# mLSTM row broadcasts on the tensor engine widened from 4 contracted rows to all 128 partitions, with the matching zero fills and signalling on the vector engine

A Trainium2 kernel in raw Bass, reviewed for correctness before it was run.

## The reference

~~~python
import jax, jax.numpy as jnp
from jax import lax
import numpy as np
D_MODEL = 1024
BATCH = 1
SEQ = 512
DEPTH = 2
MEM_LEN = 256
N_BRANCH = 4
CHUNK = 64
EPS = 1e-6
MLSTM_HEADS = 4
MLSTM_HD = D_MODEL // (N_BRANCH * MLSTM_HEADS)
MLSTM_W = MLSTM_HEADS * MLSTM_HD
CONV_WIDTH = 4
GLA_HEADS = 4
GLA_DK = D_MODEL // (2 * N_BRANCH * GLA_HEADS)
GLA_DV = D_MODEL // (N_BRANCH * GLA_HEADS)
GLA_QK_W = GLA_HEADS * GLA_DK
GLA_V_W = GLA_HEADS * GLA_DV
GLA_RANK = 16
GLA_TAU = 16.0
S5_GROUP = 16
S5_GROUPS = D_MODEL // (N_BRANCH * S5_GROUP)
S5_W = S5_GROUPS * S5_GROUP
S5_STATE = 64
S5_DT_MIN = 0.001
S5_DT_MAX = 0.1
HGRN_HEADS = 4
HGRN_DK = D_MODEL // (N_BRANCH * HGRN_HEADS)
HGRN_W = HGRN_HEADS * HGRN_DK
XATTN_HEADS = 4
XATTN_HD = D_MODEL // XATTN_HEADS
MLP_HIDDEN = 4 * D_MODEL
MIX_SPLIT_WIDTHS = (
    MLSTM_W, MLSTM_W, MLSTM_W, MLSTM_HEADS, MLSTM_HEADS, MLSTM_W,
    GLA_QK_W, GLA_QK_W, GLA_V_W, GLA_RANK, GLA_V_W,
    S5_W,
    HGRN_W, HGRN_W, HGRN_W, HGRN_W,
    N_BRANCH * D_MODEL,
)
IN_WIDTH = sum(MIX_SPLIT_WIDTHS)
kernel_name = 'hybrid_gated_parallel_mixer_block'
def rmsnorm(x, g):
    xf = x.astype(jnp.float32)
    ms = jnp.mean(xf * xf, axis=-1, keepdims=True)
    return (xf * lax.rsqrt(ms + EPS) * g.astype(jnp.float32)).astype(x.dtype)
def head_rmsnorm(y, g):
    y = y * lax.rsqrt(jnp.mean(y * y, axis=-1, keepdims=True) + EPS)
    return y.reshape(y.shape[0], y.shape[1], -1) * g.astype(jnp.float32)
def causal_depthwise_conv(x, w, b):
    k = w.shape[0]
    y = lax.conv_general_dilated(x, w.astype(x.dtype)[:, None, :], window_strides=(1,),
                                 padding=[(k - 1, 0)], dimension_numbers=('NWC', 'WIO', 'NWC'),
                                 feature_group_count=x.shape[-1])
    return y + b.astype(x.dtype)
def to_chunks(t):
    b, s, h, d = t.shape
    return t.reshape(b, s // CHUNK, CHUNK, h, d).transpose(0, 3, 1, 2, 4)
def from_chunks(t):
    b, h, nc, l, d = t.shape
    return t.transpose(0, 2, 3, 1, 4).reshape(b, nc * l, h, d)
def gate_chunks(t):
    b, s, h = t.shape
    return t.reshape(b, s // CHUNK, CHUNK, h).transpose(0, 3, 1, 2)
def mlstm_chunkwise(q, k, v, i_pre, f_pre):
    bsz, _, nh, dh = q.shape
    qc = to_chunks(q) * (dh ** -0.5)
    kc = to_chunks(k)
    vc = to_chunks(v)
    li = gate_chunks(i_pre)
    lf = jax.nn.log_sigmoid(gate_chunks(f_pre))
    b = jnp.cumsum(lf, axis=-1)
    b_end = b[..., -1]
    a = b_end[..., None] - b + li
    m_loc = jnp.max(a, axis=-1)
    w = jnp.exp(a - m_loc[..., None])
    kv_loc = jnp.einsum('bhcsk,bhcsv,bhcs->bhckv', kc, vc, w)
    n_loc = jnp.einsum('bhcsk,bhcs->bhck', kc, w)
    def step(carry, inp):
        c_st, n_st, m_st = carry
        kv_c, n_c, mloc_c, bend_c = inp
        m_new = jnp.maximum(bend_c + m_st, mloc_c)
        s_old = jnp.exp(bend_c + m_st - m_new)
        s_new = jnp.exp(mloc_c - m_new)
        c_new = s_old[..., None, None] * c_st + s_new[..., None, None] * kv_c
        n_new = s_old[..., None] * n_st + s_new[..., None] * n_c
        return (c_new, n_new, m_new), (c_st, n_st, m_st)
    init = (jnp.zeros((bsz, nh, dh, dh), q.dtype), jnp.zeros((bsz, nh, dh), q.dtype),
            jnp.zeros((bsz, nh), q.dtype))
    xs = (jnp.moveaxis(kv_loc, 2, 0), jnp.moveaxis(n_loc, 2, 0),
          jnp.moveaxis(m_loc, 2, 0), jnp.moveaxis(b_end, 2, 0))
    _, (c_in, n_in, m_in) = lax.scan(step, init, xs)
    c_in = jnp.moveaxis(c_in, 0, 2)
    n_in = jnp.moveaxis(n_in, 0, 2)
    m_in = jnp.moveaxis(m_in, 0, 2)
    causal = jnp.tril(jnp.ones((CHUNK, CHUNK), dtype=bool))
    log_d = jnp.where(causal, b[..., :, None] - b[..., None, :] + li[..., None, :], -jnp.inf)
    inter_log = b + m_in[..., None]
    m_t = jnp.maximum(jnp.max(log_d, axis=-1), inter_log)
    scores = jnp.einsum('bhctk,bhcsk->bhcts', qc, kc) * jnp.exp(log_d - m_t[..., None])
    inter = jnp.exp(inter_log - m_t)
    num = (jnp.einsum('bhcts,bhcsv->bhctv', scores, vc)
           + inter[..., None] * jnp.einsum('bhctk,bhckv->bhctv', qc, c_in))
    den = jnp.sum(scores, axis=-1) + inter * jnp.einsum('bhctk,bhck->bhct', qc, n_in)
    h = num / jnp.maximum(jnp.abs(den), jnp.exp(-m_t))[..., None]
    return from_chunks(h)
def chunk_gated_linear(q, k, v, log_g):
    qc, kc, vc, gc = [jnp.moveaxis(to_chunks(t), 2, 0) for t in (q, k, v, log_g)]
    g_cum = jnp.cumsum(gc, axis=-2)
    causal = jnp.tril(jnp.ones((CHUNK, CHUNK), dtype=bool))
    def step(s_st, inp):
        qb, kb, vb, gb = inp
        g_end = gb[:, :, -1, :]
        o_inter = jnp.einsum('bhtk,bhkv->bhtv', qb * jnp.exp(gb), s_st)
        diff = gb[:, :, :, None, :] - gb[:, :, None, :, :]
        decay = jnp.exp(jnp.where(causal[:, :, None], diff, -jnp.inf))
        att = jnp.einsum('bhtk,bhsk,bhtsk->bhts', qb, kb, decay)
        o = o_inter + jnp.einsum('bhts,bhsv->bhtv', att, vb)
        s_new = (jnp.exp(g_end)[..., None] * s_st
                 + jnp.einsum('bhsk,bhsv->bhkv', kb * jnp.exp(g_end[:, :, None, :] - gb), vb))
        return s_new, o
    nc, bsz, nh, _, dk = qc.shape
    s0 = jnp.zeros((bsz, nh, dk, vc.shape[-1]), q.dtype)
    _, o = lax.scan(step, s0, (qc, kc, vc, g_cum))
    return from_chunks(jnp.moveaxis(o, 0, 2))
def _diag_combine(e1, e2):
    a1, b1 = e1
    a2, b2 = e2
    return a1 * a2, a2 * b1 + b2
def s5_ssm(u, lam_re, lam_im, b_re, b_im, c_re, c_im, d_skip, log_step):
    f32 = jnp.float32
    bsz, s, _ = u.shape
    u = u.astype(f32).reshape(bsz, s, S5_GROUPS, S5_GROUP)
    lam = lax.complex(lam_re.astype(f32), lam_im.astype(f32))
    step = jnp.exp(log_step.astype(f32))[:, None]
    lam_bar = jnp.exp(lam * step)
    b_bar = ((lam_bar - 1.0) / lam)[..., None] * lax.complex(b_re.astype(f32), b_im.astype(f32))
    bu = jnp.einsum('bsgh,gph->bsgp', u.astype(jnp.complex64), b_bar)
    a = jnp.broadcast_to(lam_bar, bu.shape)
    _, state = lax.associative_scan(_diag_combine, (a, bu), axis=1)
    c = lax.complex(c_re.astype(f32), c_im.astype(f32))
    y = jnp.real(jnp.einsum('bsgp,ghp->bsgh', state, c)) + d_skip.astype(f32) * u
    return y.reshape(bsz, s, S5_W)
def hybrid_mixer(h, w_in, m_conv_w, m_conv_b, m_i_bias, m_f_bias, m_norm, gla_w_a2, gla_b_a,
                 gla_norm, s5_lam_re, s5_lam_im, s5_b_re, s5_b_im, s5_c_re, s5_c_im, s5_d,
                 s5_log_step, s5_w_glu, s5_b_glu, hg_lb, hg_norm, w_branch, w_out):
    f32 = jnp.float32
    dt = h.dtype
    bsz, s, _ = h.shape
    split_points = [int(i) for i in np.cumsum(MIX_SPLIT_WIDTHS)[:-1]]
    (m_q, m_k, m_v, m_i, m_f, m_o, g_q, g_k, g_v, g_a, g_r, s_u,
     r_q, r_f, r_i, r_g, gate_cols) = jnp.split(h @ w_in, split_points, axis=-1)
    def heads(t, n):
        return t.astype(f32).reshape(bsz, s, n, -1)
    qk = jax.nn.silu(causal_depthwise_conv(jnp.concatenate([m_q, m_k], axis=-1), m_conv_w, m_conv_b))
    mq, mk = jnp.split(qk, 2, axis=-1)
    hm = mlstm_chunkwise(heads(mq, MLSTM_HEADS), heads(mk, MLSTM_HEADS), heads(m_v, MLSTM_HEADS),
                         (m_i + m_i_bias).astype(f32), (m_f + m_f_bias).astype(f32))
    y_a = jax.nn.sigmoid(m_o.astype(f32)) * head_rmsnorm(hm, m_norm)
    log_a = jax.nn.log_sigmoid((g_a @ gla_w_a2 + gla_b_a).astype(f32)) / GLA_TAU
    og = chunk_gated_linear(heads(g_q, GLA_HEADS) * (GLA_DK ** -0.5), heads(g_k, GLA_HEADS),
                            heads(g_v, GLA_HEADS), heads(log_a, GLA_HEADS))
    y_b = jax.nn.silu(g_r.astype(f32)) * head_rmsnorm(og, gla_norm)
    ys = s5_ssm(s_u, s5_lam_re, s5_lam_im, s5_b_re, s5_b_im, s5_c_re, s5_c_im, s5_d, s5_log_step)
    glu_val, glu_gate = jnp.split(jax.nn.gelu(ys) @ s5_w_glu.astype(f32) + s5_b_glu.astype(f32), 2, axis=-1)
    y_c = glu_val * jax.nn.sigmoid(glu_gate)
    z = r_f.astype(f32)
    log_f = jnp.logaddexp(jnp.log(hg_lb), jnp.log1p(-hg_lb) + jax.nn.log_sigmoid(z))
    k_hg = (1.0 - hg_lb) * jax.nn.sigmoid(-z)
    oh = chunk_gated_linear(heads(jax.nn.silu(r_q), HGRN_HEADS), heads(k_hg, HGRN_HEADS),
                            heads(r_i, HGRN_HEADS), heads(log_f, HGRN_HEADS))
    y_d = jax.nn.silu(r_g.astype(f32)) * head_rmsnorm(oh, hg_norm)
    gates = jax.nn.sigmoid(gate_cols.astype(f32)).reshape(bsz, s, N_BRANCH, D_MODEL)
    branch_outs = (y_a, y_b, y_c, y_d)
    merged = jnp.zeros((bsz, s, D_MODEL), f32)
    for n in range(N_BRANCH):
        merged = merged + gates[:, :, n, :] * (branch_outs[n].astype(dt) @ w_branch[n]).astype(f32)
    return merged.astype(dt) @ w_out
def cross_attention(h, mem_n, w_q, w_kv, w_o):
    bsz, s, _ = h.shape
    q = (h @ w_q).reshape(bsz, s, XATTN_HEADS, XATTN_HD)
    k, v = jnp.split(mem_n @ w_kv, 2, axis=-1)
    k = k.reshape(bsz, -1, XATTN_HEADS, XATTN_HD)
    v = v.reshape(bsz, -1, XATTN_HEADS, XATTN_HD)
    scores = jnp.einsum('bshd,bmhd->bhsm', q, k).astype(jnp.float32) * (XATTN_HD ** -0.5)
    p = jax.nn.softmax(scores, axis=-1).astype(v.dtype)
    o = jnp.einsum('bhsm,bmhd->bshd', p, v).reshape(bsz, s, D_MODEL)
    return o @ w_o
def sq_relu_mlp(h, w1, w2):
    return jnp.square(jax.nn.relu(h @ w1)) @ w2
def setup_inputs(seed: int = 0) -> dict:
    key = jax.random.key(seed)
    ks = iter(jax.random.split(key, 40))
    f32 = jnp.float32
    def nrm(shape, scale):
        return jax.random.normal(next(ks), shape, f32) * scale
    def gain(shape):
        return 1.0 + 0.02 * jax.random.normal(next(ks), shape, f32)
    lam_im = (jnp.pi * jnp.arange(S5_STATE, dtype=f32))[None, None, :] + nrm((DEPTH, S5_GROUPS, S5_STATE), 0.01)
    return {
        'x': nrm((BATCH, SEQ, D_MODEL), 1.0),
        'mem': nrm((BATCH, MEM_LEN, D_MODEL), 1.0),
        'norm_mix': gain((DEPTH, D_MODEL)),
        'w_in': nrm((DEPTH, D_MODEL, IN_WIDTH), D_MODEL ** -0.5),
        'mlstm_conv_w': nrm((DEPTH, CONV_WIDTH, 2 * MLSTM_W), CONV_WIDTH ** -0.5),
        'mlstm_conv_b': nrm((DEPTH, 2 * MLSTM_W), 0.01),
        'mlstm_i_bias': nrm((DEPTH, MLSTM_HEADS), 0.1),
        'mlstm_f_bias': jnp.linspace(3.0, 6.0, MLSTM_HEADS, dtype=f32)[None, :] + nrm((DEPTH, MLSTM_HEADS), 0.01),
        'mlstm_norm': gain((DEPTH, MLSTM_W)),
        'gla_w_a2': nrm((DEPTH, GLA_RANK, GLA_QK_W), GLA_RANK ** -0.5),
        'gla_b_a': nrm((DEPTH, GLA_QK_W), 0.01),
        'gla_norm': gain((DEPTH, GLA_V_W)),
        's5_lam_re': -0.5 + nrm((DEPTH, S5_GROUPS, S5_STATE), 0.01),
        's5_lam_im': lam_im,
        's5_b_re': nrm((DEPTH, S5_GROUPS, S5_STATE, S5_GROUP), (2 * S5_GROUP) ** -0.5),
        's5_b_im': nrm((DEPTH, S5_GROUPS, S5_STATE, S5_GROUP), (2 * S5_GROUP) ** -0.5),
        's5_c_re': nrm((DEPTH, S5_GROUPS, S5_GROUP, S5_STATE), S5_STATE ** -0.5),
        's5_c_im': nrm((DEPTH, S5_GROUPS, S5_GROUP, S5_STATE), S5_STATE ** -0.5),
        's5_d': nrm((DEPTH, S5_GROUPS, S5_GROUP), 1.0),
        's5_log_step': jax.random.uniform(next(ks), (DEPTH, S5_GROUPS), f32,
                                          minval=float(np.log(S5_DT_MIN)), maxval=float(np.log(S5_DT_MAX))),
        's5_w_glu': nrm((DEPTH, S5_W, 2 * S5_W), S5_W ** -0.5),
        's5_b_glu': nrm((DEPTH, 2 * S5_W), 0.01),
        'hgrn_lb_logits': nrm((DEPTH, HGRN_W), 0.1),
        'hgrn_norm': gain((DEPTH, HGRN_W)),
        'w_branch': nrm((DEPTH, N_BRANCH, D_MODEL // N_BRANCH, D_MODEL), (D_MODEL // N_BRANCH) ** -0.5),
        'w_out': nrm((DEPTH, D_MODEL, D_MODEL), D_MODEL ** -0.5),
        'norm_xattn': gain((DEPTH, D_MODEL)),
        'norm_mem': gain((DEPTH, D_MODEL)),
        'xattn_w_q': nrm((DEPTH, D_MODEL, D_MODEL), D_MODEL ** -0.5),
        'xattn_w_kv': nrm((DEPTH, D_MODEL, 2 * D_MODEL), D_MODEL ** -0.5),
        'xattn_w_o': nrm((DEPTH, D_MODEL, D_MODEL), D_MODEL ** -0.5),
        'norm_mlp': gain((DEPTH, D_MODEL)),
        'mlp_w1': nrm((DEPTH, D_MODEL, MLP_HIDDEN), D_MODEL ** -0.5),
        'mlp_w2': nrm((DEPTH, MLP_HIDDEN, D_MODEL), MLP_HIDDEN ** -0.5),
        'norm_final': gain((D_MODEL,)),
    }
def reference(x, mem, norm_mix, w_in, mlstm_conv_w, mlstm_conv_b, mlstm_i_bias, mlstm_f_bias,
              mlstm_norm, gla_w_a2, gla_b_a, gla_norm, s5_lam_re, s5_lam_im, s5_b_re, s5_b_im,
              s5_c_re, s5_c_im, s5_d, s5_log_step, s5_w_glu, s5_b_glu, hgrn_lb_logits, hgrn_norm,
              w_branch, w_out, norm_xattn, norm_mem, xattn_w_q, xattn_w_kv, xattn_w_o, norm_mlp,
              mlp_w1, mlp_w2, norm_final):
    lb_all = jnp.cumsum(jax.nn.softmax(hgrn_lb_logits.astype(jnp.float32), axis=0), axis=0)
    lb_all = lb_all - lb_all[:1]
    for l in range(DEPTH):
        h = rmsnorm(x, norm_mix[l])
        x = x + hybrid_mixer(h, w_in[l], mlstm_conv_w[l], mlstm_conv_b[l], mlstm_i_bias[l],
                             mlstm_f_bias[l], mlstm_norm[l], gla_w_a2[l], gla_b_a[l], gla_norm[l],
                             s5_lam_re[l], s5_lam_im[l], s5_b_re[l], s5_b_im[l], s5_c_re[l],
                             s5_c_im[l], s5_d[l], s5_log_step[l], s5_w_glu[l], s5_b_glu[l],
                             lb_all[l], hgrn_norm[l], w_branch[l], w_out[l])
        h = rmsnorm(x, norm_xattn[l])
        x = x + cross_attention(h, rmsnorm(mem, norm_mem[l]), xattn_w_q[l], xattn_w_kv[l], xattn_w_o[l])
        h = rmsnorm(x, norm_mlp[l])
        x = x + sq_relu_mlp(h, mlp_w1[l], mlp_w2[l])
    return rmsnorm(x, norm_final)
_drawn_inputs = setup_inputs
def setup_inputs(seed=0):
    import zlib
    import numpy as np
    out = dict(_drawn_inputs(seed))
    spreads = {}
    factors = {'mlstm_conv_b': 8.0,
     'mlstm_i_bias': 64.0,
     'mlstm_norm': 7.735,
     'gla_b_a': 8.0,
     'gla_norm': 7.521,
     's5_lam_re': 64.0,
     's5_lam_im': 2.742,
     's5_b_re': 3.905,
     's5_b_im': 3.854,
     's5_c_re': 3.848,
     's5_c_im': 3.852,
     's5_log_step': 2.773,
     's5_b_glu': 8.0,
     'hgrn_lb_logits': 8.0,
     'hgrn_norm': 7.412,
     'norm_xattn': 8.0,
     'norm_mem': 8.0,
     'norm_final': 8.074,
     'norm_mlp': 2.791}
    for name, (base, spread) in spreads.items():
        noise = np.random.default_rng([zlib.crc32(name.encode()), seed]).standard_normal(out[name].shape)
        drawn = base * np.exp(spread * noise) if base else spread * noise
        out[name] = __import__('jax').numpy.asarray(drawn.astype(out[name].dtype))
    for name, factor in factors.items():
        out[name] = (out[name] * factor).astype(out[name].dtype)
    return out
~~~

## The kernel before

This version passed the check below.

Parts that the change does not touch are left out, as marked.

~~~python
from contextlib import ExitStack
import numpy as np
import concourse.bass as bass
from concourse import mybir
F32 = mybir.dt.float32
F32R = mybir.dt.float32r
I32 = mybir.dt.int32
ALU = mybir.AluOpType
ACT = mybir.ActivationFunctionType
P = 128
D = 1024
KC = D // P
SEQ = 512
DEPTH = 2
MEM = 256
CH = 64
NCH = SEQ // CH
TT = SEQ // P
EPS = 1e-6
HD = 64
GDK = 32
RANK = 16
# ... lines 23 to 25 left out
HIDDEN = 4 * D
BW = 256
NEG = -1e30
LOG_SET = "natural_log_exp_and_others"
EXP_SET = "exp_and_others"
PI = float(np.pi)
COL = {}
# ... lines 33 to 38 left out
IN_WIDTH = _at
PROW = {}
# ... lines 41 to 47 left out
NROW = _at
CCOL = {}
_at = 0
for _name, _n in (("ident", 128), ("head_mean", 128), ("mean", 128), ("ones", 64), ("neg", 64), ("reset", 512),
                  ("pair_sel", 256), ("head_sel", 256), ("parity", 2)):
    CCOL[_name] = (_at, _n)
    _at += _n
NCONST = _at
LEVELS = [0, 32, 16, 8, 4, 2, 1]
def shape_constants():
# ... lines 58 to 71 left out
    for h in range(4):
        pair[h, h // 2, 64 * (h % 2):64 * (h % 2) + 64] = 1.0
        head[h, h, :] = 1.0
    put("pair_sel", np.concatenate([pair.reshape(4, 256), np.zeros((28, 256)), pair.reshape(4, 256)]))
    put("head_sel", head.reshape(4, 256))
    put("parity", np.stack([(r // 16) % 2 == 0, (r // 16) % 2 == 1], 1).astype(np.float32))
    m = np.zeros((P, len(LEVELS), CH), np.int32)
# ... lines 79 to 102 left out
BLOCKS = block_order()
BLOCK = {name: n for n, (name, _) in enumerate(BLOCKS)}
UNIT, UNITS = {}, []
# ... lines 106 to 108 left out
NUNIT = len(UNITS)
RING = 9
UW = 2 * BW
LEAD = 5
NARROW = 80
# ... lines 114 to 119 left out
ALL_UNITS = DEPTH * NUNIT
NBLOCK = len(BLOCKS)
INNER = [sum(not is_last(v % NUNIT) for v in range(u + 1)) for u in range(ALL_UNITS)]
COME = [16 * sum(3 if UNITS[v % NUNIT][0] == "narrow" else 1 for v in range(_u % RING, _u + 1, RING)) for _u in range(ALL_UNITS)]
PER_LAYER = dict(
# ... lines 125 to 137 left out
    mlstm_ib_ready=4, mlstm_mex_v=2, mlstm_matt_ready=2, mlstm_mkt_ready=2, mlstm_ms_ready=2, mlstm_mh_ready=2,
    s5_cp_ready=2, s5_xp_ready=2, s5_kk_ready=4, s5_cl_ready=1, s5_x_ready=1, s5_ys_ready=2, s5_poly=2, s5_ge_ready=2,
    attn_base_free=1, mg_ready=8, mg_split_ready=8, attn_mmx=8, attn_mm_ready=8, x_ready=48, sq_used=21,
    attn_mx_ready=4, attn_p_ready=16, attn_osplit_ready=8, up_squared=32, up_ready=32, unscaled_hi=8,
    unscaled_ready=8)
def build(nc, ins, out):
    (x, mem, norm_mix, w_in, mlstm_conv_w, mlstm_conv_b, mlstm_i_bias, mlstm_f_bias, mlstm_norm, gla_w_a2, gla_b_a,
     gla_norm, s5_lam_re, s5_lam_im, s5_b_re, s5_b_im, s5_c_re, s5_c_im, s5_d, s5_log_step, s5_w_glu, s5_b_glu,
     hgrn_lb_logits, hgrn_norm, w_branch, w_out, norm_xattn, norm_mem, xattn_w_q, xattn_w_kv, xattn_w_o, norm_mlp,
     mlp_w1, mlp_w2, norm_final, consts, level_masks) = ins
    mem_scratch = nc.dram_tensor("mem_scratch", (P, KC * MEM), F32, kind="Internal").ap()
    ctx = ExitStack()
    with ctx:
        def sb(name, shape, dt=F32):
            return ctx.enter_context(nc.sbuf_tensor(name, shape, dt))
        X = sb("x_t", [P, KC, SEQ])
        Hhi = sb("h_hi", [P, KC, SEQ], F32R)
        Hlo = sb("h_lo", [P, KC, SEQ], F32R)
        merged_at = nc.sbuf_base
        MG = sb("merged", [P, KC, SEQ])
        MG_R = nc.alloc_sbuf_tensor_at("merged_split", [P, KC, SEQ], F32R, offset=merged_at)
        ring_at = nc.sbuf_base
        WR = sb("w_raw", [P, RING, UW])
        WLo = nc.alloc_sbuf_tensor_at("w_lo", [P, RING, UW], F32R, offset=ring_at)
        WHi = sb("w_hi", [P, RING, UW], F32R)
        work_at = nc.sbuf_base
        YR = sb("work", [P, 8 + 33, 512])
        YS_R = nc.alloc_sbuf_tensor_at("work_split", [P, 8 + 33, 512], F32R, offset=work_at)
        TH = sb("gate_t", [P, 2, SEQ])
        CO = sb("consts_sb", [P, NCONST])
        LM = sb("masks_sb", [P, len(LEVELS), CH], I32)
        PTA = sb("params_all", [P, DEPTH, NROW])
        WA2 = sb("w_a2", [RANK, P])
        BRI = sb("s5_b", [P, 2, S5_TILES, 16])
        CRI = sb("s5_c", [P, 2, 2, 64])
        LP = sb("if_rows", [36, SEQ])
        SM = sb("small", [P, 64])
        R = lambda a, n=1: YR[:, 8 + a:8 + a + n, :]
        flat = lambda ap: ap.rearrange("p a b -> p (a b)")
        Rf = lambda a, n: flat(R(a, n))
        def const(name):
            at, n = CCOL[name]
            return CO[:, at:at + n]
        ident, head_mean, mean_w = const("ident"), const("head_mean"), const("mean")
        ones64, neg_mask, reset = const("ones"), const("neg"), const("reset")
        pair_sel = const("pair_sel").rearrange("p (j m) -> p j m", j=2)
        head_sel = const("head_sel").rearrange("p (h m) -> p h m", h=4)
        parity = const("parity")
        now = [0]
        col = lambda name, n=0, ahead=0: PTA[:, now[0] + ahead, PROW[name] + n:PROW[name] + n + 1]
        colr = lambda name, n, parts: PTA[parts, now[0], PROW[name] + n:PROW[name] + n + 1]
        def of_layer(s, count):
            return s, count + now[0] * PER_LAYER[s.name]
        def psum_set(name):
            n = now[0] * NBLOCK + BLOCK[name]
            return n % 2, n // 2
        def first_unit(name):
            return now[0] * NUNIT + UNIT[name]
        G = [[ctx.enter_context(nc.psum_tensor(f"gemm{s}{b}", [P, 512], F32)) for b in range(2)] for s in range(2)]
        M = [ctx.enter_context(nc.psum_tensor(f"mix{b}", [P, 512], F32)) for b in range(4)]
        def bc(ap, axis, n):
            a = ap.unsqueeze(axis)
            shape = list(a.shape)
            shape[axis] = n
            return a.to_broadcast(shape)
        def sem(name):
            return ctx.enter_context(nc.semaphore(name))
        whole = sem
        p_dma, p_rows, p_vec, p_act, p_pe, p_out = (whole(n) for n in ("pro_loads", "pro_rows", "pro_vector", "pro_scalar", "pro_tensor", "pro_stores"))
        p_x = [whole(f"pro_x_in{t}") for t in range(TT)]
        f_vec, f_act, f_pe = (whole(n) for n in ("fin_vector", "fin_scalar", "fin_tensor"))
        v_chain, a_chain = sem("vector_steps"), sem("scalar_steps")
        raw_in = [sem(f"raw_in{i}") for i in range(RING)]
        split_hi, split_ready, unit_used = sem("split_hi"), sem("split_ready"), sem("unit_used")
        gemm_done = [sem(f"gemm_done{i}") for i in range(2)]
        gemm_free = [sem(f"gemm_free{i}") for i in range(2)]
        params_in = sem("params_in")
        head_sq, head_ms, head_rs = sem("head_squares"), sem("head_means"), sem("head_factors")
        sq_ready, sq_used, ms_done, rstd_ready = sem("sq_ready"), sem("sq_used"), sem("ms_done"), sem("rstd_ready")
        hx_ready, hi_ready, h_ready = sem("hx_ready"), sem("hi_ready"), sem("h_ready")
        u_hi, u_ready = sem("unscaled_hi"), sem("unscaled_ready")
        Uhi, Ulo = YS_R[:, 0:8, :], MG_R
        th_ready, th_used = sem("th_ready"), sem("th_used")
        ga_ready, ga_done = sem("ga_ready"), sem("ga_done")
        y_act, y_hi, y_ready = sem("y_act"), sem("y_hi"), sem("y_ready")
        mg_ready, mghi_ready, mgs_ready = sem("mg_ready"), sem("mghi_ready"), sem("mg_split_ready")
        x_ready = sem("x_ready")
        values_ready = sem("values_ready")
        VALUES_AT = {"hg": 4, "gl": 8, "mlstm": 10}
        class Mixer:
            def __init__(self, pre, tiles, dk, q, k, v, g, gr, e, xx, att, kt, state, o, sq, gscale, oscale, norm):
                self.pre, self.J, self.dk, self.gscale, self.oscale, self.norm = pre, tiles, dk, gscale, oscale, norm
                self.W = tiles * SEQ
                self.Q, self.K, self.Gc = Rf(q, tiles), Rf(k, tiles), Rf(g, tiles)
                self.V = Rf(v, 2).rearrange("p (t c) -> p t c", t=TT)
                self.GR = R(gr, 2)
                self.E = [Rf(e + tiles * i, tiles) for i in range(2)]
# ... lines 235 to 256 left out
        CIN = YR[:, 8:8 + 5, :].rearrange("p a b -> p (a b)")[:, 0:4 * 515].rearrange("p (j t) -> p j t", j=4)
        MV = Rf(5, 2).rearrange("p (t c) -> p t c", t=TT)
        MO = [R(8)[:, 0, :], sb("m_out_gate", [P, SEQ])[:, :]]
        MQK = [R(a)[:, 0, :] for a in (9, 0, 1, 2)]
        MTHG = [R(16 + j)[:, 0, :] for j in range(4)]
        MBD = Rf(14, 4).rearrange("p (h t s) -> p h t s", h=4, t=TT)
        MATT = Rf(18, 2).rearrange("p (b c) -> p b c", b=2)
        MKT = Rf(20, 2).rearrange("p (t j b v) -> p t j b v", t=TT, j=2, b=2)
        MS = [Rf(a, 2)[:, 0:7 * 128].rearrange("p (c v) -> p c v", c=7) for a in (22, 28)]
        MQT, MEM_E = R(10, 2), R(12, 2)
        MDA, MOO, MSQ = R(20, 2), R(18, 2), R(22, 2)
        MC = (HD ** -0.5) / 4.0
        MAW = Rf(32, 1)[:, 0:256].rearrange("p (t c) -> p t c", t=TT)
        MDEC = SM[:, 0:16].rearrange("p (j c) -> p j c", j=2)
        m_names = ("cin_ready", "cv_ready", "mth_ready", "a1", "v1", "aw_done", "rows_out",
                   "ib_done", "ib_ready", "mex_done", "mex_v", "mex_ready", "mqk_done", "matt_ready", "mbd_ready",
                   "mkt_done", "mkt_ready", "mkv_done", "ms_ready", "mo_done", "mh_ready", "stack_ready")
        ms = {n: sem("mlstm_" + n) for n in m_names}
        XP = Rf(0, 8).rearrange("p (r t u c) -> p r u t c", r=2, u=8, t=8)
        CL = Rf(0, 8).rearrange("p (r j t c) -> p r j t c", r=2, j=8, t=8)
        BT = Rf(8, 8).rearrange("p (t r q s) -> p t r q s", t=8, r=2, q=2)
        U4 = YR[:, 5:7, :].rearrange("p a b -> p (a b)").rearrange("p (t q n) -> p t q n", t=8, q=2)
        KTm = Rf(16, 4).rearrange("p (a u c) -> p a u c", a=2, u=8)
        SW = [Rf(20, 1).rearrange("p (t n) -> p t n", t=8), Rf(21, 1).rearrange("p (t n) -> p t n", t=8)]
        TB = [sb(f"s5_phases{n}", [P, 512])[:, :].rearrange("p (t n) -> p t n", t=8) for n in range(2)]
        SZ = [Rf(24, 1), Rf(25, 1)]
        ST = [Rf(28, 1), Rf(29, 1), Rf(30, 1)]
        SX = [Rf(31, 1).rearrange("p (t n) -> p t n", t=8), Rf(32, 1).rearrange("p (t n) -> p t n", t=8)]
        UU = R(26, 2)
        T4 = [Rf(20, 4), Rf(28, 4)]
        GATE_AHEAD = {1: R(10, 2), 2: R(12, 2)}
        WGLU = Rf(8, 2).rearrange("p (k c) -> p k c", k=2)
        YS, GE = R(20, 2), R(22, 2)
        CT = YR[:, 4, :].rearrange("p (r c) -> p r c", r=2)
        PW = sb("s5_pw", [P, 2, 9, 8])
        PS = sb("s5_small", [P, 24, 8])
# ... lines 293 to 299 left out
        MBASE = Rf(28, 4).rearrange("p (k m) -> p k m", k=KC)
        MMhi = YS_R[:, 28:32, :].rearrange("p a b -> p (a b)").rearrange("p (k m) -> p k m", k=KC)
        MMlo = YS_R[:, 32:36, :].rearrange("p a b -> p (a b)").rearrange("p (k m) -> p k m", k=KC)
        MMX = Rf(16, 4).rearrange("p (k m) -> p k m", k=KC)
        KTt = Rf(28, 4).rearrange("p (k m) -> p k m", k=KC)
        VM = YR[:, 0:4, :].rearrange("p a b -> p (a b)").rearrange("p (m c) -> p m c", m=2)
        PB = [Rf(0, 2).rearrange("p (t m) -> p t m", t=TT), Rf(2, 2).rearrange("p (t m) -> p t m", t=TT)]
        PTB = [R(4, 2), R(6, 2)]
        OThi, OTlo = YS_R[:, 16:24, :], YS_R[:, 24:32, :]
        RC, RN = SM[:, 24:28], SM[:, 28:32]
        AST = PS[:, 0:8, :].rearrange("p a b -> p (a b)").rearrange("p (n t) -> p n t", n=4)
# ... lines 311 to 317 left out
        APT = M[2:4]
        up_a, up_v, uphi, uplo = sem("up_relu"), sem("up_squared"), sem("up_hi"), sem("up_ready")
        FB = [G[(DEPTH * NBLOCK - 2) % 2], G[(DEPTH * NBLOCK - 1) % 2], M[0:2], M[2:4]]
        UPX = [TH[:, b, :] for b in range(2)]
        NS = R(32)[:, 0, :]
        MHID = [[YS_R[:, 16 * b + 8 * p:16 * b + 8 * p + 8, :] for p in range(2)] for b in range(2)]
        YB = [[YS_R[:, 4 * b:4 * b + 2, :], YS_R[:, 4 * b + 2:4 * b + 4, :]] for b in range(2)]
        BRANCH_AT = {3: 0, 1: 1, 0: 0, 2: 1}
        BRANCH_NO = {3: 0, 1: 1, 0: 2, 2: 3}
# ... lines 327 to 486 left out
        def _(pe):
            def mm(o, w, a, start=True, stop=True):
                return pe.matmul(o, w, a, start=start, stop=stop, skip_group_check=True)
            def parts(name, hi, lo, kind="fm", n=SEQ, ready=None, ready_at=0):
# ... lines 491 to 494 left out
                for un in range(units):
# ... lines 496 to 500 left out
                    for reg in range(nt):
                        for k in range(kcs):
# ... lines 503 to 529 left out
                            for q, (a, b) in enumerate(ops):
                                i = mm(o, a, b, start=start and q == 0, stop=last and q == 2)
                            if ends:
                                i.then_inc(gemm_done[s], 2 if kind == "narrow" else 1)
# ... lines 534 to 544 left out
            def norm(n):
                pe.wait_ge(*of_layer(sq_used, 7 * n + 7))
                mm(M[3][:, :], mean_w, NS).then_inc(ms_done, 1)
            def norm_tokens(n, bank):
                pe.wait_ge(*of_layer(sq_used, 7 * n + 7))
                for t in range(TT):
                    i = mm(bank[:, t:t + 1], NS[:, t * P:(t + 1) * P], mean_w[:, 0:1])
                return i
            def scores(m, l):
# ... lines 554 to 566 left out
                for h in range(4):
                    rows = slice(m.dk * (h % m.per), m.dk * (h % m.per) + m.dk)
                    base = (h // m.per) * SEQ
                    for c in range(NCH):
                        at_ = m.score_cols(h) + (c // 2) * CH
                        tok = slice(base + c * CH, base + c * CH + CH)
                        i = mm(m.score_bank(l, h)[64 * (c % 2):64 * (c % 2) + 64, at_:at_ + CH], kk[rows, tok], qq[rows, tok])
                i.then_inc(m.lev_done, 1)
            def decayed_keys(m):
# ... lines 576 to 581 left out
            def state_in(m):
                pe.wait_ge(*of_layer(m.kt_ready, m.J))
                pe.wait_ge(*of_layer(values_ready, VALUES_AT[m.pre]))
                for h in range(4):
                    r0 = m.dk * (h % m.per)
                    for c in range(NCH):
                        p0 = 64 * (c % 2)
                        at_ = (h // m.per) * 256 + (c // 2) * HD
                        i = mm(M[2 + c % 2][r0:r0 + m.dk, at_:at_ + HD], m.KT[p0:p0 + 64, c // 2, m.dk * h:m.dk * h + m.dk],
                               m.V[p0:p0 + 64, c // 2, HD * h:HD * h + HD])
                i.then_inc(m.kv_done, 1)
            def outputs(m):
                pe.wait_ge(*of_layer(m.s_ready, 2))
                for j in range(2):
                    for t in range(TT):
                        for a in range(2):
                            part = slice(64 * a, 64 * a + 64)
                            for h in (2 * j, 2 * j + 1):
                                rows = slice(64 * (h % 2), 64 * (h % 2) + 64)
                                at_ = m.slot(h) * 256 + t * CH
                                i = mm(M[2 * a + j][rows, t * CH:(t + 1) * CH], m.V[part, t, HD * h:HD * h + HD], m.att[part, at_:at_ + CH], start=t == 0, stop=False)
                    i.then_inc(m.within, 1)
                for j in range(2):
                    pe.wait_ge(*of_layer(m.within, j + 1))
                    for c in range(1, NCH):
                        for h in (2 * j, 2 * j + 1):
                            rows = slice(64 * (h % 2), 64 * (h % 2) + 64)
                            jt, r0 = h // m.per, m.dk * (h % m.per)
                            at_ = (c // 2) * CH
                            i = mm(M[2 * (c % 2) + j][rows, at_:at_ + CH], m.S[r0:r0 + m.dk, jt, c - 1, :],
                                   m.Q[r0:r0 + m.dk, jt * SEQ + c * CH:jt * SEQ + (c + 1) * CH], start=False, stop=True)
                    i.then_inc(m.o_done, 1)
            def head_norm(n, sq):
                for j in range(2):
                    pe.wait_ge(*of_layer(head_sq, 2 * n + j + 1))
                    mm(M[2 + j][:, :], head_mean, sq[:, j, :]).then_inc(head_ms, 1)
            H = (lambda k: Hhi[:, k, :], lambda k: Hlo[:, k, :])
            def gate_gemm(n, c):
# ... lines 620 to 627 left out
            U = (lambda k: Uhi[:, k, :], lambda k: Ulo[:, k, :])
# ... lines 629 to 645 left out
            XB = lambda k: (M[0], M[1], M[2], M[3], G[1][0], G[1][1], M[0], M[1])[k]
# ... lines 647 to 656 left out
            for L in range(DEPTH):
# ... lines 658 to 688 left out
                pe.wait_ge(*of_layer(params_in, 16 * 5))
                mm(M[2][:, :], WA2[:, :], R(32)[0:RANK, 0, :]).then_inc(ga_done, 1)
                rest(block)
                pe.wait_ge(*of_layer(gl.gate_in, 2))
# ... lines 693 to 708 left out
                rest(block)
                state_in(hg)
                block = parts("m_k", *H)
                some(block, 2)
                outputs(hg)
                some(block, 1)
                head_norm(0, hg.SQ)
                rest(block)
                scores(gl, 0)
                block = parts("m_v", *H, kind="tm")
                some(block, 3)
                scores(gl, 1)
                rest(block)
                block = parts("m_o", *H)
                some(block, 2)
                scores(gl, 2)
                rest(block)
                branch_gemm(3, 0)
                scores(gl, 3)
                block = gate_parts(3, 1)
                some(block, 3)
                scores(gl, 4)
                rest(block)
                branch_gemm(3, 1)
                block = gate_parts(3, 2)
                some(block, 1)
                scores(gl, 5)
                rest(block)
                scores(gl, 6)
                branch_gemm(3, 2)
                block = gate_parts(3, 3)
                decayed_keys(gl)
                some(block, 1)
                state_in(gl)
                rest(block)
                branch_gemm(3, 3)
                outputs(gl)
                block = parts("s_u", *H)
                some(block, 1)
                head_norm(1, gl.SQ)
                rest(block)
                gate_gemm(1, 0)
                pe.wait_ge(*of_layer(ms["stack_ready"], 1))
                for t in range(TT):
                    i = pe.transpose(M[0][:, t * 64:(t + 1) * 64], R(23)[0:64, 0, t * P:(t + 1) * P], ident[0:64, 0:64])
                i.then_inc(ms["aw_done"], 1)
                pe.wait_ge(*of_layer(head_rs, 8))
                for j in range(2):
                    mm(M[1 + j][:, :], pair_sel[0:4, j, :], R(24)[0:4, 0, :]).then_inc(ms["ib_done"], 1)
                    if j:
                        pe.wait_ge(*of_layer(ms["rows_out"], 1))
                    mm(M[3 if j == 0 else 0][:, :], pair_sel[32:36, j, :], R(28)[32:36, 0, :]).then_inc(ms["aw_done"], 1)
                branch_gemm(1, 0)
                gate_gemm(1, 1)
                pe.wait_ge(*of_layer(ms["ib_ready"], 4))
                pe.wait_ge(*of_layer(ms["rows_out"], 3))
                bm = R(22)[0:4, 0, :].rearrange("p (t a c) -> p t a c", a=2, c=CH)
                for hp in range(2):
                    for j in range(2):
                        for a in range(2):
                            i = mm(M[hp][64 * a:64 * a + 64, j * 256:j * 256 + 256], head_sel[0:4, 2 * j + hp, :], bm[:, :, a, :])
                    i.then_inc(ms["mex_done"], 1)
                for h in range(4):
                    rows = slice(64 * (h % 2), 64 * (h % 2) + 64)
                    for c in range(NCH):
                        tok = slice(c * CH, c * CH + CH)
                        at_ = (h // 2) * 256 + (c // 2) * CH
                        i = mm(M[2 + h % 2][64 * (c % 2):64 * (c % 2) + 64, at_:at_ + CH], MQK[2 + h // 2][rows, tok], MQK[h // 2][rows, tok])
                i.then_inc(ms["mqk_done"], 1)
                branch_gemm(1, 1)
                pe.wait_ge(*of_layer(ms["mex_v"], 2))
                for j in range(2):
                    for t in range(TT):
                        i = pe.transpose(M[j][:, t * P:(t + 1) * P], MQK[2 + j][:, t * P:(t + 1) * P], ident)
                    i.then_inc(ms["mkt_done"], 1)
                gate_gemm(1, 2)
                pe.wait_ge(*of_layer(ms["mkt_ready"], 2))
                pe.wait_ge(*of_layer(ms["matt_ready"], 2))
                pe.wait_ge(*of_layer(values_ready, VALUES_AT["mlstm"]))
                for h in range(4):
                    rows = slice(64 * (h % 2), 64 * (h % 2) + 64)
                    for c in range(NCH):
                        p0 = 64 * (c % 2)
                        bank = M[2 * (c % 2) + h // 2]
                        at_ = (c // 2) * 128
                        w = MKT[p0:p0 + 64, c // 2, h // 2, h % 2, :]
                        mm(bank[rows, at_:at_ + 64], w, MV[p0:p0 + 64, c // 2, HD * h:HD * h + HD])
                        i = mm(bank[rows, at_ + 64:at_ + 128], w, ones64[p0:p0 + 64, :])
                i.then_inc(ms["mkv_done"], 1)
                branch_gemm(1, 2)
                gate_gemm(1, 3)
                pe.wait_ge(*of_layer(ms["mbd_ready"], 1))
                pe.wait_ge(*of_layer(ms["ms_ready"], 2))
                halves = [(hp, slice(64 * hp, 64 * hp + 64)) for hp in range(2)]
                for part in (1, 0):
                    for j in range(2):
                        for t in range(TT):
                            for hp, rows in halves:
                                h = 2 * j + hp
                                w = MV[:, t, HD * h:HD * h + HD] if part == 0 else ones64
                                mm(M[2 * part + j][rows, t * P:(t + 1) * P], w, MBD[:, hp * 2 + j, t, :], start=t == 0, stop=False)
                    for j in range(2):
                        for c in range(1, NCH):
                            for hp, rows in halves:
                                i = mm(M[2 * part + j][rows, c * CH:(c + 1) * CH], MS[j][rows, c - 1, 64 * part:64 * part + 64],
                                       MQT[rows, j, c * CH:(c + 1) * CH], start=False, stop=True)
                        i.then_inc(ms["mo_done"], 1)
                branch_gemm(1, 3)
                gate_gemm(0, 0)
# ... lines 818 to 838 left out
                for f in range(2):
                    for u in range(8):
                        for i4 in range(4):
                            t = 4 * f + i4
                            for r in range(2):
                                i = mm(kk[32 * i4:32 * i4 + 32, f, u, :], XP[:, r, u, t, :], CT[:, r, 32 * t:32 * t + 32],
                                       start=r == 0, stop=r == 1)
                    if f == 0:
# ... lines 847 to 854 left out
                for t in range(8):
                    for r in range(2):
                        at_ = (2 * (t // 4) + r) * 64
                        for q in range(2):
                            for a in range(2):
                                half = slice(64 * a, 64 * a + 64)
                                i = mm(M[t % 4][half, at_:at_ + 64], BT[:, t, r, q, half], U4[:, t, q, :], start=q == 0, stop=q == 1)
                i.then_inc(ss["w_done"], 1)
                branch_gemm(0, 2)
# ... lines 864 to 868 left out
                for f in range(2):
                    for d in range(S5_T):
                        mm(M[f][:, d * 64:512], KTm[:, f, d, :], flat(un[:, f, 0:S5_T - d, :]), start=d == 0, stop=False)
                    for j in range(S5_T):
                        for i4 in range(4):
                            t = 4 * f + i4
                            for r in range(2):
                                i = mm(M[f][32 * i4:32 * i4 + 32, j * 64 + 1:j * 64 + 64], CL[:, r, j, t, :], SX[r][:, t, 0:63],
                                       start=False, stop=r == 1)
                    i.then_inc(ss["y_done"], 1)
# ... lines 879 to 881 left out
                for n in range(4):
                    for k in range(2):
                        i = mm(M[n][:, :], WGLU[:, k, n * P:(n + 1) * P], GE[:, k, :], start=k == 0, stop=k == 1)
                    i.then_inc(ss["glu_done"], 1)
                gate_gemm(2, 2)
# ... lines 887 to 895 left out
                def attn_scores(h):
# ... lines 897 to 899 left out
                    for t in range(TT):
                        for k in range(2):
                            i = mm(score_pair(h)[t // 2][:, (t % 2) * 256:(t % 2) * 256 + 256], MG[:, 2 * h + k, t * P:(t + 1) * P],
                                   KTt[:, 2 * h + k, :], start=k == 0, stop=k == 1)
                    i.then_inc(at["sc_done"], 1)
# ... lines 905 to 920 left out
                def attn_out(h, k):
# ... lines 922 to 925 left out
                    for m in range(2):
                        i = mm(out_pair(h)[k][:, :], VM[:, m, h * 256 + k * P:h * 256 + (k + 1) * P], PTB[h % 2][:, m, :],
                               start=m == 0, stop=m == 1)
                    i.then_inc(at["o_done"], 1)
# ... lines 930 to 987 left out
        def _(act):
# ... lines 989 to 1096 left out
            YSRC = {3: hg.O, 1: gl.O, 0: MOO, 2: YS}
            XB = (M[0], M[1], M[2], M[3], G[1][0], G[1][1], M[0], M[1])
# ... lines 1099 to 1117 left out
            for L in range(DEPTH):
# ... lines 1119 to 1232 left out
                feed_past("s_u")
                act.wait_ge(*of_layer(ms["v1"], 1))
                do(act.activation(R(19)[0:4, 0, :], LP[r32, :], ACT.Copy), ms["a1"])
                head_rstd(1, gl.SQ)
                act.wait_ge(*of_layer(ms["v1"], 2))
                do(act.activation(R(24)[0:4, 0, :], R(24)[0:4, 0, :], ACT.Exp))
                do(act.activation(R(23)[r32, 0, :], R(25)[0:4, 0, :], ACT.Exp))
# ... lines 1240 to 1246 left out
                gate(1, 0)
                act.wait_ge(*of_layer(ms["aw_done"], 1))
                do(act.activation(flat(MAW), M[0][:, 0:256], ACT.Copy), ms["rows_out"])
                act.wait_ge(*of_layer(y_ready, 4))
                for j in range(2):
                    act.wait_ge(*of_layer(ms["aw_done"], 2 + j))
                    do(act.activation(MEM_E[:, j, :], M[3 if j == 0 else 0][:, :], ACT.Copy), ms["rows_out"])
                gate(1, 1)
# ... lines 1255 to 1401 left out
        def _(dve):
# ... lines 1403 to 1528 left out
            XB = (M[0], M[1], M[2], M[3], G[1][0], G[1][1], M[0], M[1])
# ... lines 1530 to 1538 left out
            for L in range(DEPTH):
# ... lines 1540 to 1641 left out
                merge(3, 0)
                conv(0)
                conv(1)
                pick(gl, 4)
                level_mul(gl, 5)
                level_mul(gl, 6)
                def silu_of(j):
                    dve.wait_ge(*of_layer(ms["mth_ready"], j + 1))
                    stt(MQK[j], MTHG[j], 1.0, MQK[j], ALU.add, ALU.mult)
                last_decay(gl)
                conv(2)
                pick(gl, 5)
                decayed(gl)
                conv(3)
                merge(3, 1)
                silu_of(0)
                silu_of(1)
                pick(gl, 6)
                decayed_queries(gl)
                merge(3, 2)
                states(gl)
                silu_of(2)
                silu_of(3)
                dve.wait_ge(*of_layer(ms["a1"], 1))
                stt(LP[32:36, :], LP[32:36, :], 0.0, R(21)[32:36, 0, :], ALU.min, ALU.subtract, ms["v1"])
                merge(3, 3)
                dve.wait_ge(*of_layer(ss["sin_ready"], 1))
                Ur, Ui = PW[:, 0], PW[:, 1]
                do(dve.memset(Ur[:, 0, :], 1.0))
                do(dve.memset(Ui[:, 0, :], 0.0))
                do(dve.tensor_copy(Ur[:, 1, :], pr(3)))
                do(dve.tensor_copy(Ui[:, 1, :], pr(4)))
                def cmul(orr, oi, ar, ai, br, bi, t1, t2, s=None):
                    tt(t1, ar, br, ALU.mult)
                    tt(t2, ai, bi, ALU.mult)
                    tt(orr, t1, t2, ALU.subtract)
                    tt(t1, ar, bi, ALU.mult)
                    tt(t2, ai, br, ALU.mult)
                    tt(oi, t1, t2, ALU.add, s)
                def powers(w):
                    t1, t2 = S5T[0][:, 0:8 * w].rearrange("p (a b) -> p a b", b=8), S5T[1][:, 0:8 * w].rearrange("p (a b) -> p a b", b=8)
                    cmul(Ur[:, w + 1:2 * w + 1, :], Ui[:, w + 1:2 * w + 1, :], Ur[:, 1:w + 1, :], Ui[:, 1:w + 1, :],
                         Ur[:, w:w + 1, :].to_broadcast([P, w, 8]), Ui[:, w:w + 1, :].to_broadcast([P, w, 8]), t1, t2)
                powers(1)
                powers(2)
                dve.wait_ge(*of_layer(ms["a1"], 2))
                dve.wait_ge(*of_layer(gl.o_done, 2))
                lf, bb, mt, bmr, st, it, wx = (R(n)[0:4, 0, :] for n in (19, 20, 21, 22, 23, 24, 25))
                do(dve.memset(R(23)[0:64, 0, :], 0.0))
                do(dve.tensor_tensor_scan(bb, reset[0:4, :], lf, 0.0, ALU.mult, ALU.add))
                do(dve.tensor_tensor_scan(mt, lf, LP[0:4, :], 0.0, ALU.add, ALU.max))
                tt(bmr, bb, mt, ALU.subtract)
                tt(st, LP[0:4, :], bb, ALU.subtract)
                ck = lambda ap: ap.rearrange("p (c t) -> p c t", t=CH)
                do(dve.memset(SM[0:4, 52:53], 0.0))
                do(dve.tensor_copy(SM[0:4, 53:60], ck(mt)[:, 0:7, CH - 1]))
                tt(ck(it), ck(bmr), SM[0:4, 52:60].unsqueeze(2).to_broadcast([4, NCH, CH]), ALU.add)
                tt(ck(wx), ck(st), ck(bmr)[:, :, CH - 1:CH].to_broadcast([4, NCH, CH]), ALU.add, ms["v1"])
                branch_out(1, gl.O, gl.SQ, 1, "gla_norm", silu_gate(gl))
                powers(4)
                do(dve.tensor_copy(pr(17), Ur[:, 8, :]))
                do(dve.tensor_copy(pr(18), Ui[:, 8, :]))
                tt(Ur[:, :, :], Ur[:, :, :], PS[:, 8:17, :], ALU.mult)
                tt(Ui[:, :, :], Ui[:, :, :], PS[:, 8:17, :], ALU.mult)
                tt(pr(5), re_, re_, ALU.mult)
                tt(pr(6), im_, im_, ALU.mult)
                tt(pr(5), pr(5), pr(6), ALU.add)
                do(dve.reciprocal(pr(5), pr(5)))
                ts(pr(6), Ur[:, 1, :], -1.0, None, ALU.add)
                tt(pr(7), pr(6), re_, ALU.mult)
                tt(pr(19), Ui[:, 1, :], im_, ALU.mult)
                tt(pr(7), pr(7), pr(19), ALU.add)
                tt(pr(7), pr(7), pr(5), ALU.mult)
                tt(pr(19), Ui[:, 1, :], re_, ALU.mult)
                tt(pr(20), pr(6), im_, ALU.mult)
                tt(pr(19), pr(19), pr(20), ALU.subtract)
                tt(pr(19), pr(19), pr(5), ALU.mult)
                c8 = lambda ap: ap.unsqueeze(2).to_broadcast([P, 8, 16])
                dve.wait_ge(*of_layer(ms["stack_ready"], 1))
                bb_r, bb_i, t1, t2 = (Rf(21, 1)[:, n * 128:(n + 1) * 128].rearrange("p (t h) -> p t h", t=8) for n in range(4))
                cmul(bb_r, bb_i, BRI[:, 0], BRI[:, 1], c8(pr(7)), c8(pr(19)), t1, t2)
                do(dve.tensor_copy(BRI[:, 0], bb_r))
                do(dve.tensor_copy(BRI[:, 1], bb_i))
                for j in range(2):
                    dve.wait_ge(*of_layer(ms["ib_done"], j + 1))
                    tt(MQT[:, j, :], MQK[j], M[1 + j][:, :], ALU.mult)
                    do(dve.tensor_copy(MDEC[:, j, :], ck(M[1 + j][:, :])[:, :, CH - 1]), ms["ib_ready"])
                do(dve.nop(), ms["ib_ready"])
                do(dve.nop(), ms["ib_ready"])
                merge(1, 0)
                dve.wait_ge(*of_layer(ms["rows_out"], 1))
                for hp in range(2):
                    for j in range(2):
                        o = MATT[:, hp, j * 256:(j + 1) * 256].rearrange("p (t c) -> p t c", t=TT)
                        a = MAW[:, :, 2 * j + hp:2 * j + hp + 1].to_broadcast([P, TT, CH])
                        tt(o, a, bc(neg_mask, 1, TT), ALU.add)
                do(dve.tensor_copy(TB[0][:, :, 0], pr(17)))
# ... lines 1739 to 1746 left out
                phases(8, 20)
                for hp in range(2):
                    dve.wait_ge(*of_layer(ms["mex_done"], hp + 1))
                    tt(MATT[:, hp, :], M[hp][:, :], MATT[:, hp, :], ALU.add, ms["mex_v"])
                do(dve.memset(MBD[0:64, :, :, 64:128], 0.0))
                do(dve.memset(MBD[64:128, :, :, 0:64], 0.0))
                dve.wait_ge(*of_layer(ms["mex_ready"], 1))
                dve.wait_ge(*of_layer(ms["mqk_done"], 1))
                for hp in range(2):
                    tt(MATT[:, hp, :], MATT[:, hp, :], M[2 + hp][:, :], ALU.mult, ms["matt_ready"])
                merge(1, 1)
                for j in range(2):
# ... lines 1759 to 1964 left out
_INS = ['x', 'mem', 'norm_mix', 'w_in', 'mlstm_conv_w', 'mlstm_conv_b', 'mlstm_i_bias', 'mlstm_f_bias', 'mlstm_norm',
# ... lines 1966 to 1968 left out
def kernel(**inputs):
# ... lines 1970 to 1976 left out
    for name, a in [(n, inputs[n]) for n in _INS] + [("consts", consts), ("level_masks", masks)]:
        a = _np.ascontiguousarray(a)
        arrays[f"in_{name}_dram"] = a
        args.append(nc.dram_tensor(f"in_{name}_dram", a.shape, _mybir.dt.from_np(a.dtype), kind="ExternalInput").ap())
    out = nc.dram_tensor("out_0_dram", (1, SEQ, D), _mybir.dt.float32, kind="ExternalOutput").ap()
# ... lines 1982 to 1985 left out
~~~

## The change

The mLSTM branch spreads its per-head gate rows over the partitions with selector matmuls that contracted only rows 0:4 or 32:36. The change contracts over all 128 partitions instead, using the same constant selectors. To make the extra rows contribute nothing, the vector engine zeroes `R(22)` to `R(24)` and `R(28)` before the gate rows are written into them. The last fill signals `v1`, the semaphore by which the vector engine releases the scalar engine's row work.

~~~diff
--- before.py
+++ after.py
@@ -182,8 +182,9 @@
         ones64, neg_mask, reset = const("ones"), const("neg"), const("reset")
         pair_sel = const("pair_sel").rearrange("p (j m) -> p j m", j=2)
         head_sel = const("head_sel").rearrange("p (h m) -> p h m", h=4)
         parity = const("parity")
+        pair_low, pair_high = pair_sel, pair_sel
         now = [0]
         col = lambda name, n=0, ahead=0: PTA[:, now[0] + ahead, PROW[name] + n:PROW[name] + n + 1]
         colr = lambda name, n, parts: PTA[parts, now[0], PROW[name] + n:PROW[name] + n + 1]
         def of_layer(s, count):
@@ -753,21 +754,21 @@
                     i = pe.transpose(M[0][:, t * 64:(t + 1) * 64], R(23)[0:64, 0, t * P:(t + 1) * P], ident[0:64, 0:64])
                 i.then_inc(ms["aw_done"], 1)
                 pe.wait_ge(*of_layer(head_rs, 8))
                 for j in range(2):
-                    mm(M[1 + j][:, :], pair_sel[0:4, j, :], R(24)[0:4, 0, :]).then_inc(ms["ib_done"], 1)
+                    mm(M[1 + j][:, :], pair_low[:, j, :], R(24)[:, 0, :]).then_inc(ms["ib_done"], 1)
                     if j:
                         pe.wait_ge(*of_layer(ms["rows_out"], 1))
-                    mm(M[3 if j == 0 else 0][:, :], pair_sel[32:36, j, :], R(28)[32:36, 0, :]).then_inc(ms["aw_done"], 1)
+                    mm(M[3 if j == 0 else 0][:, :], pair_high[:, j, :], R(28)[:, 0, :]).then_inc(ms["aw_done"], 1)
                 branch_gemm(1, 0)
                 gate_gemm(1, 1)
                 pe.wait_ge(*of_layer(ms["ib_ready"], 4))
                 pe.wait_ge(*of_layer(ms["rows_out"], 3))
-                bm = R(22)[0:4, 0, :].rearrange("p (t a c) -> p t a c", a=2, c=CH)
+                bm = R(22)[:, 0, :].rearrange("p (t a c) -> p t a c", a=2, c=CH)
                 for hp in range(2):
                     for j in range(2):
                         for a in range(2):
-                            i = mm(M[hp][64 * a:64 * a + 64, j * 256:j * 256 + 256], head_sel[0:4, 2 * j + hp, :], bm[:, :, a, :])
+                            i = mm(M[hp][64 * a:64 * a + 64, j * 256:j * 256 + 256], head_sel[:, 2 * j + hp, :], bm[:, :, a, :])
                     i.then_inc(ms["mex_done"], 1)
                 for h in range(4):
                     rows = slice(64 * (h % 2), 64 * (h % 2) + 64)
                     for c in range(NCH):
@@ -1686,9 +1687,10 @@
                 powers(2)
                 dve.wait_ge(*of_layer(ms["a1"], 2))
                 dve.wait_ge(*of_layer(gl.o_done, 2))
                 lf, bb, mt, bmr, st, it, wx = (R(n)[0:4, 0, :] for n in (19, 20, 21, 22, 23, 24, 25))
-                do(dve.memset(R(23)[0:64, 0, :], 0.0))
+                do(dve.memset(R(22, 3), 0.0))
+                do(dve.memset(R(28)[:, 0, :], 0.0), ms["v1"])
                 do(dve.tensor_tensor_scan(bb, reset[0:4, :], lf, 0.0, ALU.mult, ALU.add))
                 do(dve.tensor_tensor_scan(mt, lf, LP[0:4, :], 0.0, ALU.add, ALU.max))
                 tt(bmr, bb, mt, ALU.subtract)
                 tt(st, LP[0:4, :], bb, ALU.subtract)
~~~

## The check

The check is the build for the chip, then a run in the instruction-level simulator with its race detector on. The run must end, and the outputs must be finite and agree with the reference within bounds. The ways it can end:

A. it passes
B. a data race: two accesses to the same memory (SBUF, PSUM or DRAM) that nothing orders, a PSUM bank conflict among them
C. a semaphore race: a wait that different increments can meet, or an increment or clear that is not ordered with a wait and can change what the wait sees
D. deadlock or hang: instructions wait on each other for ever, whether the build finds the cycle, the simulator stops, or the run times out
E. NaN or inf turns up in an output or on the way
F. wrong values: finite, but they differ from the reference by more than the check allows
G. a read of memory that was never written or still holds another tile's data, or an access out of bounds
H. the build refuses the kernel: no space, an operand or instruction that the hardware rules do not allow, or a check of the builder such as low-precision accumulation
I. the chip stops the program with an error

## The review, before the run

**Semaphore `v1`, the riskiest part.** Before the change, the shown code raises `v1` twice per layer on the vector engine:
- `stt(LP[32:36, :], ..., ms["v1"])` makes it 1.
- `tt(ck(wx), ..., ALU.add, ms["v1"])` makes it 2.

The scalar engine waits for 1 before it reads `LP[r32, :]`. It then waits for 2 before `activation(R(24)[0:4, 0, :], R(24)[0:4, 0, :], ACT.Exp)` and the `Exp` from `R(25)[0:4]` into `R(23)[r32]`.

The change adds a third increment, `do(dve.memset(R(28)[:, 0, :], 0.0), ms["v1"])`, between those two. Neither scalar wait is edited. `PER_LAYER` is not edited either, and it must hold 2 for `mlstm_v1`, because 3 would have hung layer 1 before the change.

In layer 0 the values become `stt` = 1, the `R(28)` fill = 2 and `wx` = 3. The wait for 2 is now met by the fill. At that moment both scans, `bmr`, `st`, the `SM` copies, `it` (`R(24)[0:4]`) and `wx` (`R(25)[0:4]`) are still to run on the vector engine. The scalar engine may therefore read and overwrite `R(24)[0:4]` while the vector engine writes it. It may also read `R(25)[0:4]` before `wx` lands.

In layer 1 the waits are for 3 and 4. Layer 0's `wx` already gives 3, so the read of `LP[r32]` no longer waits for that layer's `stt`. The `stt` gives 4, so the `Exp` is released before even the fills.

**Whether something else orders the two.** `head_rstd(1, gl.SQ)` stands in front of the wait on the scalar engine. It depends on the tensor engine's `head_norm`, which follows `outputs(gl)`. Nothing shown in that path waits for the vector engine's `it` or `wx`. `branch_out(1, ...)` comes after `wx` on the vector queue. The scalar engine may arrive late in simulated time, but that is not an ordering edge. The Trainium skill's architecture overview says engines run in parallel and meet only through semaphores.

**Selectors.** `pair_sel` has ones in rows 0:4 and again in rows 32:36. For `pair_low` the moving `R(24)` is zero outside 0:4, and for `pair_high` `R(28)` should be zero outside 32:36. Neither group is counted twice. `head_sel` fills rows 0:4, and the remaining constant rows should be zero. Safe.

**Zero fills.** `memset(R(22, 3), 0.0)` covers `R(22)`, `R(23)` and `R(24)` on all partitions. It precedes `bmr`, `st` and `it` on the same queue, through `do`. It also replaces the old `R(23)[0:64]` fill, so the transpose of `R(23)[0:64]` still sees zeros. Safe.

**Reuse of the tiles.** `gl.o_done` at 2 is awaited before the fills, so the tensor engine's reads for the GLA output are finished. `R(22)` to `R(24)` already lost rows at this point, so no live full-height tile should sit there. `R(28)` is newly written by the vector engine here. The writer of `R(28)[32:36]` lies in lines that are left out. If it is the scalar engine after the wait for 2, layer 0 orders it after the fill, but in layer 1 the early release lets it run before the fill.

**Matmul shapes.** 128 contracted rows with 128 or 64 output rows and 512 or 256 columns fit one PSUM bank. Banks, `ib_done`, `aw_done` and `mex_done` counts are unchanged. Safe.

**Hang.** Where the waits are `wait_ge` and the increments are in order, as here, surplus increments only release waits sooner. Every shown `v1` increment is on the vector queue, in order, so the counter itself is not contested; what breaks is the data behind it.

**Least trusted place:** the `ms["v1"]` on the `R(28)` fill, against the unchanged `act.wait_ge(*of_layer(ms["v1"], 2))`. The race detector should report `R(24)` or `R(25)` between the vector and scalar engines. Without the detector, the values would probably be wrong.

A 6%, B 81%, C 5%, D 1%, E 1%, F 4%, G 1%, H 1%, I 0%.

Forecast: B

## The result

The version read memory that it had not written, or went out of bounds.

~~~text
RuntimeError: Attempt to read data for sbuf tensor work (id: 14) accessed memory that's partially uninitialized
~~~

## The repair

A later version passed the same check. Against the failing version:

~~~diff
--- before.py
+++ after.py
@@ -1683,19 +1683,19 @@
                     t1, t2 = S5T[0][:, 0:8 * w].rearrange("p (a b) -> p a b", b=8), S5T[1][:, 0:8 * w].rearrange("p (a b) -> p a b", b=8)
                     cmul(Ur[:, w + 1:2 * w + 1, :], Ui[:, w + 1:2 * w + 1, :], Ur[:, 1:w + 1, :], Ui[:, 1:w + 1, :],
                          Ur[:, w:w + 1, :].to_broadcast([P, w, 8]), Ui[:, w:w + 1, :].to_broadcast([P, w, 8]), t1, t2)
                 powers(1)
                 powers(2)
                 dve.wait_ge(*of_layer(ms["a1"], 2))
                 dve.wait_ge(*of_layer(gl.o_done, 2))
                 lf, bb, mt, bmr, st, it, wx = (R(n)[0:4, 0, :] for n in (19, 20, 21, 22, 23, 24, 25))
                 do(dve.memset(R(22, 3), 0.0))
-                do(dve.memset(R(28)[:, 0, :], 0.0), ms["v1"])
+                do(dve.memset(R(28)[:, 0, :], 0.0))
                 do(dve.tensor_tensor_scan(bb, reset[0:4, :], lf, 0.0, ALU.mult, ALU.add))
                 do(dve.tensor_tensor_scan(mt, lf, LP[0:4, :], 0.0, ALU.add, ALU.max))
                 tt(bmr, bb, mt, ALU.subtract)
                 tt(st, LP[0:4, :], bb, ALU.subtract)
                 ck = lambda ap: ap.rearrange("p (c t) -> p c t", t=CH)
                 do(dve.memset(SM[0:4, 52:53], 0.0))
                 do(dve.tensor_copy(SM[0:4, 53:60], ck(mt)[:, 0:7, CH - 1]))
                 tt(ck(it), ck(bmr), SM[0:4, 52:60].unsqueeze(2).to_broadcast([4, NCH, CH]), ALU.add)
                 tt(ck(wx), ck(st), ck(bmr)[:, :, CH - 1:CH].to_broadcast([4, NCH, CH]), ALU.add, ms["v1"])
~~~

## Why

**The fault.** The change adds a third `v1` increment per layer to the two in the shown code, and puts it too early:

`do(dve.memset(R(28)[:, 0, :], 0.0), ms["v1"])`

The scalar engine's waits were left as they were. It waits for 1 before it reads `LP[r32, :]`. It then passes `act.wait_ge(*of_layer(ms["v1"], 2))` to start the two `Exp` activations.

**The count in layer 0**, over the shown increments, all on the vector queue:
- `stt(LP[32:36, :], ..., ms["v1"])` makes 1.
- The new fill of `R(28)` makes 2.
- `tt(ck(wx), ..., ALU.add, ms["v1"])` makes 3.

Before the change, `wx` made 2, so the wait for 2 meant that the vector engine's gate rows of this sequence were finished. After the change the fill meets that wait. Between the fill and `wx` the vector queue still has to run both scans, `bmr`, `st`, the `SM` writes and `it`.

**From there to the message.** Once released, the scalar engine first runs `Exp` on `R(24)[0:4]`. Those bytes are already written, because `do(dve.memset(R(22, 3), 0.0))` covers `R(22)` to `R(24)`. It then runs `act.activation(R(23)[r32, 0, :], R(25)[0:4, 0, :], ACT.Exp)`. `R(25)[0:4]` is `wx`, the last row block of the sequence, and neither fill of the change covers it. All `R(n)` are slices of the tensor named "work", which the message names. An early read of `R(25)` fits "partially uninitialized".

The simulator could stop at this read before the conflicting vector write had run. That would explain why an unwritten read was reported and not a race.

**The repair.** It removes only `, ms["v1"]` from the `R(28)` fill. `v1` is back to two shown increments per layer, and the wait for 2 is again met only by `wx`. This cures the fault: the missing order is restored and nothing is hidden by an added fill. The `R(28)` fill needs no signal of its own for readers behind that wait: it precedes `wx` on the same queue, and the increment sits on the `wx` instruction itself; the later version passed without that signal.

The widened selector matmuls, the `pair_low` and `pair_high` names and the larger fills all stay in the version that passes. Since that version passes with them, they are not the fault on their own.

**Not settled.** The message names a tensor, not an instruction or a trip. Scalar lines after the two `Exp` calls are left out, and one of them could be the reader. Earlier writers of `R(25)` could also lie in left-out lines. Layer 0 is the likelier trip, because by layer 1 `R(25)[0:4]` has been written at least once, by layer 0's `wx`. In layer 1 the wait would be for 4, and that layer's `stt` would already give it (not run).

## On a chip

Yes, it can do harm, depending on timing: the scalar engine could exponentiate whatever `R(24)` and `R(25)` held, and the vector engine could overwrite the result in place, giving wrong mLSTM gates with nothing to flag the unwritten read. This rests on the kernel's semaphore counts and on the Trainium skill's architecture overview, which says engines run in parallel, meet only through semaphores, and that unsynchronised access to shared memory is a real hazard. No chip run is shown.

## The review in hindsight

The review named the cause, the extra `v1` on the `R(28)` fill against the unchanged wait for 2, but chose B where the run gave G, at 1%.

The step that went wrong is "The race detector should report `R(24)` or `R(25)` between the vector and scalar engines." It took for granted that an unordered pair is reported as a race. It did not ask what the bytes held when the early reader arrived.

The review had written that the scalar engine "may also read `R(25)[0:4]` before `wx` lands". The shown code separates the two tiles. `memset(R(22, 3), 0.0)` gives `R(24)` defined bytes, while `R(25)` lies just outside the fill and its only shown writer in this sequence is `wx`. In layer 0 that makes a read of unwritten memory a live outcome, worth far more than 1%. Whether left-out lines write `R(25)` earlier could not be checked.

## What to carry to other kernels

When an increment is added to a counting semaphore, recount every wait on it in every loop trip and name the instruction that now meets each one; a surplus increment releases waiters early and need not hang anything. For each waiter released early, ask whether its input has ever been written at that point. On the first trip the failure can appear as a read of unwritten memory before the conflicting write has run. Before giving a fill its own signal, check whether each of its readers already waits on the increment of a later compute instruction on the same queue.
